# A change to a kernel

A Trainium2 kernel in Tile. Each change is traced through the code before it is run; then its result is given, and at the end why.

## The inputs

From the reference program:

~~~python
D_MODEL = 1024
BATCH = 1
SEQ = 512
DEPTH = 1
CHUNK = 64
N_META = 16
QBLK = 128
SB_HEADS = 8
SB_HEAD_DIM = D_MODEL // SB_HEADS
DF_HEADS = 8
DF_HEAD_DIM = D_MODEL // (2 * DF_HEADS)
SB_W = SB_HEADS * SB_HEAD_DIM
DF_QK_W = DF_HEADS * 2 * DF_HEAD_DIM
DF_V_W = DF_HEADS * 2 * DF_HEAD_DIM
IN_W = 3 * SB_W + 2 * DF_QK_W + DF_V_W
D_FF = -(-(8 * D_MODEL) // (3 * 256)) * 256
EPS = 1e-6
kernel_name = 'hybrid_stickbreak_diffattn_block'
_drawn_inputs = setup_inputs
def setup_inputs(seed: int = 0) -> dict:
    key = jax.random.key(seed)
    ks = jax.random.split(key, 20)
    f32 = jnp.float32
    nrm = lambda k, shape, scale: (jax.random.normal(k, shape, f32) * scale)
    gain = lambda k, shape: 1.0 + 0.05 * jax.random.normal(k, shape, f32)
    return {
        'x': jax.random.normal(ks[0], (BATCH, SEQ, D_MODEL), f32),
        'meta': nrm(ks[1], (N_META, D_MODEL), 1.0),
        'norm_mix_g': gain(ks[2], (DEPTH, D_MODEL)),
        'w_in': nrm(ks[3], (DEPTH, D_MODEL, IN_W), D_MODEL ** -0.5),
        'w_gate': nrm(ks[4], (DEPTH, D_MODEL, 2 * D_MODEL), D_MODEL ** -0.5),
        'b_gate': nrm(ks[5], (DEPTH, 2 * D_MODEL), 0.1),
        'lam_q1': nrm(ks[6], (DEPTH, DF_HEAD_DIM), 0.1),
        'lam_k1': nrm(ks[7], (DEPTH, DF_HEAD_DIM), 0.1),
        'lam_q2': nrm(ks[8], (DEPTH, DF_HEAD_DIM), 0.1),
        'lam_k2': nrm(ks[9], (DEPTH, DF_HEAD_DIM), 0.1),
        'subln_g': gain(ks[10], (DEPTH, 2 * DF_HEAD_DIM)),
        'w_br_sb': nrm(ks[11], (DEPTH, SB_W, D_MODEL), SB_W ** -0.5),
        'w_br_df': nrm(ks[12], (DEPTH, DF_V_W, D_MODEL), DF_V_W ** -0.5),
        'w_out': nrm(ks[13], (DEPTH, D_MODEL, D_MODEL), D_MODEL ** -0.5),
        'norm_ffn_g': gain(ks[14], (DEPTH, D_MODEL)),
        'w_ffn_gate': nrm(ks[15], (DEPTH, D_MODEL, D_FF), D_MODEL ** -0.5),
        'w_ffn_up': nrm(ks[16], (DEPTH, D_MODEL, D_FF), D_MODEL ** -0.5),
        'w_ffn_down': nrm(ks[17], (DEPTH, D_FF, D_MODEL), D_FF ** -0.5),
        'norm_final_g': gain(ks[18], (D_MODEL,)),
    }
def setup_inputs(seed=0):
    import zlib
    import numpy as np
    out = dict(_drawn_inputs(seed))
    spreads = {}
    factors = {'lam_q1': 172.336, 'lam_k2': 200.0, 'lam_k1': 8.0}
    for name, (base, spread) in spreads.items():
        noise = np.random.default_rng([zlib.crc32(name.encode()), seed]).standard_normal(out[name].shape)
        drawn = base * np.exp(spread * noise) if base else spread * noise
        out[name] = __import__('jax').numpy.asarray(drawn.astype(out[name].dtype))
    for name, factor in factors.items():
        out[name] = (out[name] * factor).astype(out[name].dtype)
    return out
~~~

## The kernel

This version passes the check below. Parts that the changes do not touch are left out, as marked.

~~~python
import math
from contextlib import ExitStack
import concourse.bass as bass
import concourse.tile as tile
from concourse import mybir
from concourse.masks import make_identity
from concourse._compat import with_exitstack
F32 = mybir.dt.float32
F32R = mybir.dt.float32r
BF16 = mybir.dt.bfloat16
AF = mybir.ActivationFunctionType
ALU = mybir.AluOpType
AX = mybir.AxisListType
P = 128
D = 1024
SEQ = 512
NM = 16
L = NM + SEQ
KT = D // P
# ... lines 20 to 23 left out
DFF = 2816
NFF = DFF // P
# ... lines 26 to 32 left out
STAGE, READY, START = 5, 3, 4
SEVEN = 2
@with_exitstack
def block_kernel(ctx: ExitStack, tc: tile.TileContext, x, meta, norm_mix_g, w_in, w_gate, b_gate,
                 lam_q1, lam_k1, lam_q2, lam_k2, subln_g, w_br_sb, w_br_df, w_out, norm_ffn_g,
                 w_ffn_gate, w_ffn_up, w_ffn_down, norm_final_g, out):
    nc = tc.nc
    PSUM = bass.MemoryType.PSUM
    w_in, w_gate, w_br_sb, w_br_df, w_out = (w[0].rearrange("(kt p) c -> p kt c", p=P) for w in (w_in, w_gate, w_br_sb, w_br_df, w_out))
    w_fg, w_fu, w_fd = (w[0].rearrange("(kt p) c -> p kt c", p=P) for w in (w_ffn_gate, w_ffn_up, w_ffn_down))
    const = ctx.enter_context(tc.tile_pool(name="const", bufs=1))
    wpool = ctx.enter_context(tc.tile_pool(name="wpool", bufs=4))
    xtp = ctx.enter_context(tc.tile_pool(name="xtp", bufs=1))
    small = ctx.enter_context(tc.tile_pool(name="small", bufs=4))
    ps_z = ctx.enter_context(tc.tile_pool(name="ps_z", bufs=2, space=PSUM))
    ps_mm = ctx.enter_context(tc.tile_pool(name="ps_mm", bufs=4, space=PSUM))
    def mm_tile():
        return ps_mm.tile([P, 512], F32, tag="mm", name="mm")
    def tr_tile():
        return ps_mm.tile([P, 512], F32, tag="mm", name="tr")
    def z_tile():
        return ps_z.tile([P, 2, 512], F32, tag="z", name="z")
    def use_table(name):
        tc.keep_in_program_order(nc.scalar.preload_act_table_set(name))
    LN_EXP = "natural_log_exp_and_others"
    use_table(LN_EXP)
    cast = {}
    def split(hi, lo, src, lo_eng=None, hi_copy=None):
# ... lines 61 to 66 stand in the diff
        stream.append((key, view, c0, 512, k0, k0 + 2))
    for h in range(NH):
        for i in (0, 1, 2) if h < SEVEN else (2, 1, 0):
            cols(("sb", h, i), w_in, i * D + h * P)
        if h > 2:
            rows(("y_sb", h - 3), w_br_sb, (h + 1) % 2 * 512, (h - 3) // 2 * 2)
    for h in range(NH):
        for i in range(3):
            cols(("df", h, i), w_in, (3 + i) * D + h * P)
        if h < 3:
            rows(("y_sb", h + 5), w_br_sb, (h + 1) % 2 * 512, (h + 5) // 2 * 2)
        else:
            rows(("y_df", h - 3), w_br_df, (h + 1) % 2 * 512, (h - 3) // 2 * 2)
    rows(("y_df", 5), w_br_df, 512, 4)
    cols(("gate", 0, 0), w_gate, 0)
    cols(("gate", 1, 0), w_gate, D)
    cols(("gate", 0, 1), w_gate, P)
    cols(("gate", 1, 1), w_gate, D + P)
    for i in range(2):
        rows(("y_df", 6 + i), w_br_df, i * 512, 6)
    for f in range(2, KT):
        for br in range(2):
            cols(("gate", br, f), w_gate, br * D + f * P)
# ... lines 90 to 101 stand in the diff
            ("a22", "t4", 0))
    for w, _, _ in DOWN:
        for k0 in DK:
            if w in raw_at:
                k, c0 = raw_at[w]
# ... lines 107 to 124 stand in the diff
    staged, loaded = [], {}
    fpools = {}
    ops = {}
    def sevens(key):
        return key[0] == "sb" and key[1] >= SEVEN
    def stage_one():
        n = len(staged)
        if n == len(stream):
            return False
        key, view, c0, cw, k0, k1 = stream[n]
        if n >= first_down + 3 and "slots" not in fpools:
            return False
        if key[0] == "fu" and key[1]:
            if "w" not in fpools:
                return False
            st = fpools["w"].tile([P, KT, P], F32, tag="wsu", bufs=2, name="wsu")
        elif sevens(key) and key[2] == 1:
            st = fpools["a"].tile([P, KT, P], F32, tag="wsu", name="wsu")
        else:
            slot = (n - first_down) % 7 - 3 if n >= first_down else -1
            if slot < 0:
                st = wpool.tile([P, 1024 // cw, cw], F32, tag="wst", bufs=3, name="wst")[:, 0:k1 - k0]
# ... lines 147 to 152 stand in the diff
    def stage(upto):
        while len(staged) < upto and stage_one():
            pass
    def parts(n):
        k, _, _, cw, k0, k1 = stream[n]
        loaded[k] = tuple(wpool.tile([P, 1024 // cw, cw], F32R, tag=t, name=t)[:, 0:k1 - k0] for t in ("wh", "wl"))
        return loaded[k]
    def generic(n):
        wh, wl = parts(n)
        split(wh, wl, staged[n], nc.gpsimd if n < 3 else None)
    K1, K2 = slice(0, 4), slice(4, 8)
    def chunk():
        return tuple(wpool.tile([P, KT, P], F32R, tag=t, name=t) for t in ("wh", "wl"))
    def c1(f, g, u, pool, bufs):
        wh, wl = chunk()
        split(wh, wl, g)
        ops[f, "a11"], ops[f, "a12"] = (wh[:, K1], wl[:, K1]), (wh[:, K2], wl[:, K2])
    def c2(f, g, u, pool, bufs):
        s = pool.tile([P, KT, P], F32, tag="s21", bufs=bufs, name="s21")
        nc.vector.tensor_tensor(s[:, K2], u[:, K1], u[:, K2], op=ALU.add)
        nc.vector.tensor_tensor(s[:, K1], s[:, K2], g[:, K1], op=ALU.add)
        wh, wl = chunk()
        split(wh, wl, s)
        ops[f, "s2"], ops[f, "s1"] = (wh[:, K1], wl[:, K1]), (wh[:, K2], wl[:, K2])
        ops[f, "s"] = s
    def c3(f, g, u, pool, bufs):
        nc.vector.tensor_tensor(u[:, K1], g[:, K1], u[:, K1], op=ALU.add)
        wh, wl = chunk()
        split(wh, wl, u)
        ops[f, "s3"], ops[f, "a22"] = (wh[:, K1], wl[:, K1]), (wh[:, K2], wl[:, K2])
    def c4(f, g, u, pool, bufs):
        s = ops[f, "s"]
        nc.vector.tensor_tensor(g[:, K2], s[:, K1], g[:, K2], op=ALU.add)
        wh, wl = chunk()
        split(wh[:, K1], wl[:, K1], g[:, K2])
        ops[f, "s4"] = wh[:, K1], wl[:, K1]
    prep, prep_at = [], {}
    for n in range(START, first_ffn):
        key = stream[n][0]
        fns = [] if sevens(key) else [generic]
        if sevens(key) and key[2] < 2:
            fns = [c1, c2, c3] if key[2] else [generic, c4]
        for fn in fns:
            prep_at[key if fn is generic else (fn, key[0:2])] = len(prep)
            prep.append((fn, n if fn is generic else key[0:2]))
    prepared = {"n": 0}
    def prepare(upto):
        for fn, f in prep[prepared["n"]:upto]:
            at = f if fn is generic else at_of[f + ((2,) if fn is c1 else (1,))]
            stage(at + STAGE - 1)
            if fn is generic:
                fn(f)
            else:
                u = at_of[f + (1,)]
                fn(f, staged[at_of[f + (2,)]], staged[u], fpools["a"], 1)
            prepared["n"] += 1
    def weights(key):
        at = at_of[key]
        if at < START:
            return loaded[key]
        if at >= first_ffn:
            return fpools["down"](key)
        prepare(prep_at[key] + (READY if at < at_of["df", 0, 0] else 2))
        return loaded[key]
    def mm3(ps, pairs, start=True, stop=True, skip=False):
        n = len(pairs)
        for i, (ah, al, bh, bl) in enumerate(pairs):
# ... lines 220 to 222 left out
    def proj(ps, w, act, tok, ks=(0, KT)):
        (wh, wl), (ah, al) = w, act
        mm3(ps, [(wh[:, k], wl[:, k], ah[:, k, tok], al[:, k, tok]) for k in range(*ks)], ks[0] == 0, ks[1] == KT)
    def halves(key, act, tok, evac, by_token=False):
# ... lines 227 to 239 left out
        def second():
            proj(cell["ps"], weights(key), act, tok, (4, KT))
# ... lines 242 to 245 left out
    xtp.tile([P, 48], F32, name="pad_x")
    xT_h = xtp.tile([P, KT, XP], F32R, tag="xT_h", name="xT_h")
    xT_l = xtp.tile([P, KT, XP], F32R, tag="xT_l", name="xT_l")
    xT = (xT_h, xT_l)
    ydram = ctx.enter_context(tc.tile_pool(name="ydram", bufs=1, space=bass.MemoryType.DRAM))
    y_count, y_out = [0], []
    tA = xtp.tile([P, 2, 2, 4, HL], F32R, tag="y_sb", name="tA")
    y_part = {n: [ydram.tile([P, SEQ], F32, name=f"{n}_{f}") for f in range(KT)] for n in ("y_sb", "y_df")}
    mid = ExitStack()
    opool = mid.enter_context(tc.tile_pool(name="opool", bufs=2))
# ... lines 256 to 265 left out
    stage(2)
    for t in range(2, NQ):
        nc.sync.dma_start(xs[:, t], xv[:, t])
    stage(4)
# ... lines 270 to 280 left out
    g_mix, g_ffn, bg = pcol[:, 0:8], pcol[:, 8:16], pcol[:, 16:32]
    def rstd(ss, n=1, scale=1.0 / D, more=None):
        v, r, u = (small.tile([P, n], F32, tag=f"rs_{c}{n}", name="rs", bufs=2 if n == 1 else 1) for c in "vru")
        nc.scalar.activation(r, ss, AF.Ln, scale=scale, bias=eps_t if more is None else more)
        nc.vector.tensor_scalar(v, ss, scale, EPS if more is None else more, op0=ALU.mult, op1=ALU.add)
        nc.scalar.activation(r, r, AF.Exp, scale=-0.5)
        def newton(steps=(0, 1, 2)):
            for i in steps:
                if i == 1:
                    nc.vector.tensor_scalar(u, u, -0.5, 1.5, op0=ALU.mult, op1=ALU.add)
                elif i == 2:
                    nc.vector.tensor_tensor(r, r, u, op=ALU.mult)
                elif n == 1:
# ... lines 294 to 302 left out
    ap_ = att.enter_context(tc.tile_pool(name="att", bufs=1))
# ... lines 304 to 317 left out
    def product(f, w, t, ps, start):
        (wh, wl), (th, tl) = ops[f, w], t
        mm3(ps, [(wh[:, k], wl[:, k], th[:, k], tl[:, k]) for k in range(4)], start, True, True)
    H1, H2 = slice(0, HL), slice(HL, L)
    xsum = {}
    def seven_units(f, vT, k_neg):
# ... lines 324 to 326 left out
        def run(w, t, i, start):
            prepare(prep_at[{"a": c1, "s": c2}[w[0]] if w in ("a11", "a12", "s1", "s2") else c4 if w == "s4" else c3, f] + READY)
            product(f, w, xsum[t], e[i], start)
        def u1():
            e.extend(mm_tile()[:, 0:HL] for _ in range(3))
            qq.extend((pair(), pair()))
            run("a11", "b11", 0, True)
            run("a12", "b21", 1, True)
            with tc.high_priority(offset=EVAC):
                nc.scalar.copy(qq[0][:, 0], e[0])
                nc.vector.tensor_tensor(vT[:, H1], e[1], qq[0][:, 0], op=ALU.add)
        def u2():
            run("s2", "t2", 0, False)
            with tc.high_priority(offset=EVAC):
                nc.scalar.copy(qq[0][:, 1], e[0])
            run("s1", "t1", 2, True)
        def u3():
            run("s3", "t3", 0, False)
            with tc.high_priority(offset=EVAC):
                nc.scalar.copy(qq[1][:, 0], e[0])
                nc.vector.scalar_tensor_tensor(qq[1][:, 1], e[2], -1.0, qq[1][:, 0], op0=ALU.mult, op1=ALU.subtract)
                k_neg(qq[1][:, 1], H2, 1.0)
        def u4():
            run("a22", "t4", 0, False)
            with tc.high_priority(offset=EVAC):
                k_neg(e[0], H1, -1.0)
            run("s4", "b22", 2, False)
            with tc.high_priority(offset=EVAC):
                nc.vector.tensor_tensor(vT[:, H2], e[2], qq[0][:, 1], op=ALU.add)
# ... lines 356 to 362 left out
    def sum_units():
        half = {"b11": (K1, H1), "b12": (K1, H2), "b21": (K2, H1), "b22": (K2, H2)}
        for n in ("b11", "b21", "b22"):
            xsum[n] = tuple(v[:, half[n][0], half[n][1]] for v in xT)
        for i, n in enumerate(("t1", "t2", "t3", "t4")):
            both = (tA, tB["t"])[i // 2]
            xsum[n] = both[:, 0, i % 2], both[:, 1, i % 2]
        sub, add = ALU.subtract, ALU.add
        def steps(ks):
            f = {n: opool.tile([P, 2, HL], F32, tag=f"sg{i % 2}", name="f_" + n) for i, n in enumerate(("t1", "t2", "t3", "t4"))}
            def whole(n, b):
                k, s = half[b]
                k = slice(k.start + ks.start, k.start + ks.stop)
                nc.vector.tensor_tensor(f[n], xT_h[:, k, s].bitcast(F32), xT_l[:, k, s].bitcast(F32), op=add)
            def cut(n, scale=1.0):
                th, tl = (v[:, ks] for v in xsum[n])
                nc.scalar.activation(th, f[n], AF.Copy, scale=scale)
                nc.vector.scalar_tensor_tensor(tl, f[n], scale, th.bitcast(F32), op0=ALU.mult, op1=sub)
            def s1():
                whole("t1", "b11")
                whole("t3", "b12")
                nc.vector.tensor_tensor(f["t1"], f["t1"], f["t3"], op=sub)
                whole("t2", "b22")
                nc.vector.tensor_tensor(f["t3"], f["t2"], f["t3"], op=sub)
                nc.vector.tensor_tensor(f["t2"], f["t1"], f["t2"], op=add)
            def s2():
                whole("t4", "b21")
                nc.vector.tensor_tensor(f["t4"], f["t2"], f["t4"], op=sub)
                cut("t2", -1.0)
                for n in ("t1", "t3", "t4"):
                    cut(n)
            return s1, s2
        return [u for ks in (slice(0, 2), slice(2, 4)) for u in steps(ks)]
    def v_units(key, d):
        vT = d["vT"] = ap_.tile([P, L], F32, tag="vT", bufs=1, name="vT")
        def turn():
# ... lines 399 to 406 left out
            nc.vector.tensor_tensor(vl, pv[:, 0:3], vh.bitcast(F32), op=ALU.subtract)
# ... lines 408 to 414 left out
    def attn_out(blocks, d, lo_rows, banks):
# ... lines 416 to 420 left out
        def turn(j, pt):
# ... lines 422 to 426 left out
            nc.vector.tensor_tensor(a_l[:, c], pt[:, 0:n], a_h[:, c].bitcast(F32), op=ALU.subtract)
        def turn_first():
            for j, pt in enumerate(banks()):
                turn(j, pt)
        def turn_rest():
            p2, pt = banks()
# ... lines 433 to 452 left out
    def sb_units(h):
# ... lines 454 to 459 left out
        def q_evac(ps):
            nc.scalar.activation(qh, ps, AF.Copy, scale=SB_SCALE)
            nc.vector.scalar_tensor_tensor(ql, ps, SB_SCALE, qh.bitcast(F32), op0=ALU.mult, op1=ALU.subtract)
        def k_evac(ps, s, scale):
            nc.scalar.activation(kh[:, s], ps, AF.Copy, scale=scale)
            nc.vector.scalar_tensor_tensor(kl[:, s], ps, scale, kh[:, s].bitcast(F32), op0=ALU.mult, op1=ALU.subtract)
# ... lines 466 to 468 left out
    def sb_head(h, d, o_h, o_l):
# ... lines 470 to 483 left out
        for z, n in ((zA, 416), (zB, HL)):
# ... lines 485 to 488 left out
            nc.scalar.activation(e, e, AF.Exp, scale=-1.0)
            nc.scalar.activation(e, e, AF.Ln, bias=1.0)
            nc.vector.scalar_tensor_tensor(s, zz, 0.0, e, op0=ALU.max, op1=ALU.add)
            sf = s.rearrange("p a b -> p (a b)")
            for a, b in (((0, 144), (144, 416), (416, 832)) if n == 416 else ((0, L),)):
                f = sf[:, a:b][:, ::-1]
                nc.vector.tensor_tensor_scan(f, f, f, 0.0, op0=ALU.add, op1=ALU.bypass)
            nc.vector.tensor_tensor(s, zz, s, op=ALU.subtract)
            nc.scalar.activation(s, s, AF.Exp)
            res.append(sf)
        base = ((0, 0), (0, 144), (0, 416), (1, 0))
        t1, t2, av = attn_out(lambda t, k0, k1: res[base[t][0]][:, base[t][1] + k0:base[t][1] + k1], d, 96,
                              lambda: (lambda z: (z[:, 0], z[:, 1]))(z_tile()))
        yield 4 if h + 1 < SEVEN else 5
        t1()
        yield 1
        t2()
# ... lines 506 to 508 left out
        nc.vector.tensor_tensor(o_l, ps, o_h.bitcast(F32), op=ALU.subtract)
    def df_units(h):
# ... lines 511 to 520 left out
        def q_evac(ps):
            for c in range(2):
                a, b = hs[c], hs[1 - c]
                nc.scalar.activation(q[c][a], ps[a], AF.Copy, scale=DF_SCALE)
                nc.vector.scalar_tensor_tensor(q[c][b], ps[a], DF_SCALE, q[c][a].bitcast(F32),
                                               op0=ALU.mult, op1=ALU.subtract)
        def k_evac(ps, s, scale):
            for c in range(2):
                a = hs[c]
                nc.scalar.activation(k[c][a, 0, s], ps[a], AF.Copy, scale=scale)
                nc.vector.scalar_tensor_tensor(k[c][a, 1, s], ps[a], scale, k[c][a, 0, s].bitcast(F32),
                                               op0=ALU.mult, op1=ALU.subtract)
# ... lines 533 to 537 left out
    def df_head(h, d, o_h, o_l):
# ... lines 539 to 548 left out
        def biased(t, c, zz, po, bb):
            nc.vector.tensor_tensor_reduce(po, zz, bb, scale=1.0, scalar=-3.0e38, op0=ALU.add, op1=ALU.max,
# ... lines 551 to 565 left out
        def maps(t):
# ... lines 567 to 571 left out
            with tc.high_priority(offset=EVAC):
# ... lines 573 to 576 left out
                nc.vector.scalar_tensor_tensor(pr[:, 0], pr[:, 1], rc[:, 1:2], pr[:, 0], op0=ALU.mult, op1=ALU.add)
# ... lines 578 to 580 left out
        if late:
            late.pop(0)()
# ... lines 583 to 588 left out
        t1, t2, av = attn_out(lambda t, k0, k1: prs[t][:, 0, k0:k1], d, 64, lambda: (tr_tile(), tr_tile()))
        yield 3 if h < NH - 1 else 2
        t1()
        yield 1
        t2()
        yield 1
        ps = av()
        of = ap_.tile([P, SEQ], F32, tag="of", name="of")
# ... lines 597 to 599 left out
        nc.scalar.copy(of, ps)
        eng = nc.gpsimd if h < NH - 1 else nc.vector
        eng.tensor_tensor(sq, of, of, op=ALU.mult)
        split(sqh, sql, sq, lo_eng=eng)
        def norm():
# ... lines 605 to 608 left out
            nc.scalar.activation(sq, sq, AF.Exp, scale=-0.5)
            nc.vector.scalar_tensor_tensor(sq, pv, var_max, sq, op0=ALU.is_le, op1=ALU.mult)
            nc.vector.tensor_tensor(of, of, sq, op=ALU.mult)
            nc.scalar.activation(o_h, of, AF.Copy, scale=g_sub)
            nc.vector.scalar_tensor_tensor(o_l, of, g_sub, o_h.bitcast(F32), op0=ALU.mult, op1=ALU.subtract)
        late.append(norm)
    def y_units(name, i, o):
        def unit(fs):
            wh, wl = weights((name, i))
            for f in fs:
                ps = mm_tile()
                cs = slice(f % 4 * P, (f % 4 + 1) * P)
                mm3(ps, [(wh[:, k, cs], wl[:, k, cs], o[0][:, k], o[1][:, k]) for k in range(2)])
                if y_out:
                    ys = y_out[0][:, y_count[0] % KT]
                elif y_count[0] % 2:
# ... lines 625 to 631 left out
                else:
                    nc.gpsimd.dma_start(y_part[name][f], ys, accum_op=ALU.add)
        f0 = i % 2 * 4
        return [lambda: unit((f0, f0 + 1)), lambda: unit((f0 + 2, f0 + 3))]
    def gate(br, f, dst, func):
        def evac(ps):
            nc.scalar.activation(dst, ps, func, bias=bg[:, br * 8 + f:br * 8 + f + 1])
# ... lines 639 to 644 left out
    def df_constants():
        nc.vector.tensor_scalar(g_sub, pcol[:, 32:33], 1.0 - LAM_INIT, None, op0=ALU.mult)
        lam4 = opool.tile([P, 4, 64], F32, tag="sg1", name="lam4")
        for i, v in enumerate((lam_q1, lam_k1, lam_q2, lam_k2)):
# ... lines 649 to 653 left out
        nc.vector.tensor_reduce(ls2, lp, axis=AX.X, op=ALU.add)
        nc.scalar.activation(ls2, ls2, AF.Exp)
        nc.vector.tensor_scalar(nlam, ls2[:, 1:2], ls2[:, 0:1], -LAM_INIT, op0=ALU.subtract, op1=ALU.add)
# ... lines 657 to 665 left out
    order.enter_context(tc.manual_schedule(engines={E.PE, E.DVE, E.Activation}))
    warm = ap_.tile([P, 512], BF16, tag="s21", name="warm")
# ... lines 668 to 673 left out
    def warm_up(n, to=ps_w, w=512):
        for i in range(n):
            nc.tensor.matmul(to[:, 0:w], lhsT=warm_w[i % 2], rhs=warm[:, 0:w], start=True, stop=True)
# ... lines 677 to 683 left out
    def squares(t, a, on_act):
        if a == 0:
            sums[t] = [small.tile([P, 1], F32, tag=f"ss{i}", name="ss", bufs=2) for i in range(2)]
        half, to = xs[:, t, a * 512:(a + 1) * 512], sums[t][a]
        if on_act:
            nc.scalar.activation(junk[0], half, AF.Square, accum_out=to)
        else:
            nc.vector.tensor_tensor_reduce(junk[1], half, half, scale=1.0, scalar=0.0, op0=ALU.mult, op1=ALU.add,
                                           accum_out=to)
        if a == 0:
            nc.vector.tensor_scalar(to, to, 1.0 / D, EPS, op0=ALU.mult, op1=ALU.add)
    def root(t):
        return rstd(sums[t][1], more=sums[t][0])
    def scale_x(t, a, r, on_act=False):
        half = xs[:, t, a * 512:(a + 1) * 512]
        if on_act:
            nc.scalar.activation(half, half, AF.Copy, scale=r)
        else:
            nc.vector.tensor_scalar(half, half, r, None, op0=ALU.mult)
    def turn_x(t):
        for k in range(KT):
            c = k // 4 * 256 + t % 2 * P
            nc.tensor.transpose(tb[k % 4][:, c:c + P], xs[:, t, k * P:(k + 1) * P], ident)
    def evac_x(half, k):
        cs = slice(NM + half * 256, NM + (half + 1) * 256)
        p = tb[k % 4][:, k // 4 * 256:(k // 4 + 1) * 256]
        nc.scalar.activation(xT_h[:, k, cs], p, AF.Copy, scale=g_mix[:, k:k + 1])
        nc.vector.scalar_tensor_tensor(xT_l[:, k, cs], p, g_mix[:, k:k + 1], xT_h[:, k, cs].bitcast(F32),
                                       op0=ALU.mult, op1=ALU.subtract)
    for n in range(START):
        parts(n)
    def split_part(n, a, b, hi=nc.scalar.copy, lo=nc.gpsimd.tensor_tensor):
        wh, wl = loaded[stream[n][0]]
        hi(wh[:, a:b], staged[n][:, a:b])
        lo(wl[:, a:b], staged[n][:, a:b], wh[:, a:b].bitcast(F32), op=ALU.subtract)
# ... lines 719 to 728 left out
    nc.vector.tensor_reduce(ssm, pm[:, 128:256].rearrange("p (m k) -> p m k", k=KT), axis=AX.X, op=ALU.add)
# ... lines 730 to 737 left out
    gm = ap_.tile([P, NM, KT], F32, tag="w2", name="gm")
    nc.gpsimd.tensor_tensor(gm, rm.unsqueeze(2).broadcast_to([P, NM, KT]), g_mix.unsqueeze(1).broadcast_to([P, NM, KT]),
# ... lines 740 to 754 left out
    nc.vector.tensor_tensor(gm, gm, pm[:, 0:P].rearrange("p (m k) -> p m k", k=KT), op=ALU.mult)
# ... lines 756 to 758 left out
    for k in range(6, KT):
        evac_x(0, k)
    units[0]()
    split(xT_h[:, :, 0:NM], xT_l[:, :, 0:NM], gm.rearrange("p m k -> p k m"))
# ... lines 763 to 780 left out
    for k in range(KT):
# ... lines 782 to 785 left out
    stage(5)
# ... lines 787 to 803 left out
    for br in range(2):
        name, head = (("y_sb", sb_head), ("y_df", df_head))[br]
        if br:
            nc.gpsimd.memset(a_s, 0.0)
            y_out.append(xtp.tile([P, KT, SEQ], F32, tag="y_sb", name="y_out"))
        for h in range(NH):
            if (br, h) == (0, 0):
                tB["t"] = opool.tile([P, 2, 2, 4, HL], F32R, tag="y_df", name="tB", bufs=1)
                sums = sum_units()
            if (br, h) == (0, 4):
                df_constants()
            if h % 2 == 0:
                o = [opool.tile([P, 2, SEQ], F32R, tag=t, name=t) for t in ("o_h", "o_l")]
            if h + 1 < NH:
                nd, units, turn = (sb_units, df_units)[br](h + 1)
            elif br == 0:
                nd, units, turn = df_units(0)
            else:
                units, turn = [], None
            more = todo.pop(0) if todo else []
            if turn is None:
                sg0 = [gate_tile(br) for br in range(2)]
                units = more + gate(0, 0, sg0[0], AF.Identity) + gate(1, 0, sg0[1], AF.Identity)
            else:
                units = units + more[0:1] + [turn] + more[1:]
            if (br, h) == (0, 0):
                for i, u in enumerate(sums):
                    units[i] = lambda a=units[i], b=u: (a(), b())
# ... lines 832 to 839 stand in the diff
            if h % 2:
                todo += [y_units(name, h - 1 + i, o) for i in range(2)]
    sg1 = [gate_tile(br) for br in range(2)]
    units = gate(0, 1, sg1[0], AF.Identity) + gate(1, 1, sg1[1], AF.Identity)
    units[0]()
    late.pop(0)()
    for u in units[1:]:
        u()
    for units in todo:
        for u in units:
            u()
    for sg in sg0 + sg1:
        nc.scalar.activation(sg, sg, AF.Sigmoid)
    att.close()
    mgp = mid.enter_context(tc.tile_pool(name="mgp", bufs=1))
    mg_h = mgp.tile([P, KT, SEQ], F32R, name="mg_h")
    mg_l = mgp.tile([P, KT, SEQ], F32R, name="mg_l")
    def y_back(f):
        got = []
        for name in ("y_sb", "y_df"):
            y = mgp.tile([P, SEQ], F32, tag=name, name=name, bufs=2)
            nc.sync.dma_start(y, y_part[name][f])
            got.append(y)
        return got
    ys = [y_back(f) for f in range(2)]
    for f in range(KT):
        sg = (sg0, sg1)[f] if f < 2 else [gate_tile(br) for br in range(2)]
        if f + 2 < KT:
            ys.append(y_back(f + 2))
        for br, y in enumerate(ys[f]):
# ... lines 870 to 875 stand in the diff
    use_table(LN_EXP)
    hres = xtp.tile([P, NQ, D], F32, tag="y_sb", name="hres")
    for t in range(NQ):
        nc.gpsimd.dma_start(hres[:, t], xv[:, t])
    ssq = [small.tile([P, 2], F32, tag=f"ssq{t}", bufs=2, name="ssq") for t in range(NQ)]
    def accumulate(pool, name, act, nk, half, tail, done, banks):
        if banks == "z":
            zt = [z_tile() for _ in range(2)]
            acc = [zt[t // 2][:, t % 2] for t in range(NQ)]
        else:
            acc = [mm_tile() for _ in range(NQ)]
        def step(k, t):
            ah, al = act(half, k)
            wh, wl = weights((name, half, k // 2 * 2))
            q = slice(t * P, (t + 1) * P)
            mm3(acc[t], [(ah[:, q], al[:, q], wh[:, k % 2], wl[:, k % 2])], k == 0, k == nk - 1)
        cs = slice(half * 512, (half + 1) * 512)
        for k in range(nk - tail):
            for t in range(NQ):
                step(k, t)
        for t in range(NQ):
            for k in range(nk - tail, nk):
                step(k, t)
            nc.vector.tensor_tensor(hres[:, t, cs], hres[:, t, cs], acc[t], op=ALU.add)
            sq = pool.tile([P, 512], F32, tag="y_sb", bufs=2, name="sq")
            s0, s1 = ssq[t][:, 0:1], ssq[t][:, 1:2]
            nc.scalar.activation(sq, hres[:, t, cs], AF.Square, accum_out=(s1 if half else s0))
            if half == 0:
                nc.vector.tensor_scalar(s0, s0, 1.0 / D, EPS, op0=ALU.mult, op1=ALU.add)
            done(t)
    hT_h, hT_l = (xtp.tile([P, NM + KT * SEQ], F32R, tag=t, name=n)[:, NM:].rearrange("p (k t) -> p k t", t=SEQ)
# ... lines 907 to 910 left out
    tp = tp_ctx.enter_context(tc.tile_pool(name="tp", bufs=1, side="right"))
    tsum = {n: tuple(tp.tile([P, 4, 256], F32R, name=f"{n}_{c}") for c in "hl") for n in ("t1", "t2", "t4")}
    tsum["t3"] = tuple(v[:, K1, T2] for v in hT)
    for n, k, t in (("b11", K1, T1), ("b21", K2, T1), ("b22", K2, T2)):
        tsum[n] = tuple(v[:, k, t] for v in hT)
    hn = opool.tile([P, NQ, D], F32, tag="y_df", name="hn", bufs=1)
    bf = [[opool.tile([P, 4, 256], F32, tag=t, name="bf") for _ in range(2)] for t in ("o_h", "o_l")]
    def normed(t):
        r = rstd(ssq[t][:, 1:2], more=ssq[t][:, 0:1])()
        nc.vector.tensor_scalar(hn[:, t], hres[:, t], r, None, op0=ALU.mult)
    def turned(tp_):
        cs = slice(tp_ * 256, (tp_ + 1) * 256)
        banks = [z_tile() for _ in range(2)]
        for k in range(0, KT, 2):
            pt = banks[k // 4][:, k // 2 % 2]
            for i in range(2):
                for t in range(2):
                    nc.tensor.transpose(pt[:, (2 * i + t) * P:(2 * i + t + 1) * P],
                                        hn[:, 2 * tp_ + t, (k + i) * P:(k + i + 1) * P], ident)
            for i in range(2):
                g = g_ffn[:, k + i:k + i + 1]
                p = pt[:, i * 256:(i + 1) * 256]
                nc.scalar.activation(hT_h[:, k + i, cs], p, AF.Copy, scale=g)
# ... lines 934 to 953 stand in the diff
        if t == 2:
            turned(0)
    def merged(half, k):
        return mg_h[:, k], mg_l[:, k]
    accumulate(mgp, "out", merged, KT, 0, 0, lambda t: None, "z")
    accumulate(mgp, "out", merged, KT, 1, 6, done, "mm")
    early = [mm_tile(), mm_tile()]
    for ps, key in zip(early, (("fg", 0), ("fu", 0))):
        proj(ps[:, 0:256], weights(key), hT, slice(0, 256))
    bank = {}
    def rows_of(f):
        return f, staged[at_of["fg", f]], staged[at_of["fu", f]] if len(staged) > at_of["fu", f] else None, fpools.get("w"), 2
    def first(f):
# ... lines 967 to 973 stand in the diff
        proj(ps[:, 256:512], weights(key), hT, slice(256, 512))
    block_sums()
    use_table("silu_and_others")
    mid.close()
    with tc.tile_pool(name="ffn", bufs=1) as fp:
        aT = fp.tile([P, NFF, SEQ], F32, name="aT")
        gF = fp.tile([P, D], F32, name="gF")
        nc.gpsimd.dma_start(gF, norm_final_g.rearrange("(o d) -> o d", o=1).broadcast_to([P, D]))
        inner = ExitStack()
        fw = inner.enter_context(tc.tile_pool(name="ffw", bufs=1))
        fpools["w"] = fw
        jobs = [(c1, 2), (c2, 1), (c3, 1), (c4, 1)]
        for f in range(2, NFF):
            jobs += [(c2, f), (c3, f)] + [(c1, f + 1)] * (f + 1 < NFF) + [(c4, f)]
        jobs += [(generic, n) for n in range(first_down, len(stream))]
# ... lines 989 to 994 stand in the diff
                    stage(f + 3)
                fn(*((f,) if fn is generic else rows_of(f)))
                if fn is c4:
                    stage(at_of["fu", f] + 6)
            made["n"] = max(made["n"], upto)
        def at_job(fn, f):
            return jobs.index((fn, f))
        def quarter(name, bufs=2):
            return fw.tile([P, 256], F32, tag=name, bufs=bufs, name=name)
        def first_out(f):
            e1, e2 = bank[f]
            sg = fw.tile([P, SEQ], F32, tag="sg", bufs=2, name="sg")
            bank[f] = e1, e2, z_tile()[:, 0, 0:256], sg
            with tc.high_priority(offset=EVAC):
                q1 = quarter("q1")
                nc.scalar.copy(q1, e1)
                nc.vector.tensor_tensor(sg[:, T1], e2, q1, op=ALU.add)
            nc.scalar.activation(sg[:, T1], sg[:, T1], AF.Silu)
        def second(f):
            e1, e2, e3, sg = bank[f]
            qx, qy = quarter("qx"), quarter("qy")
            product(f, "s2", tsum["t2"], e1, False)
            with tc.high_priority(offset=EVAC):
                nc.scalar.copy(qx, e1)
            ready(at_job(c3, f) + 2)
            product(f, "s1", tsum["t1"], e3, True)
            product(f, "s3", tsum["t3"], e1, False)
            with tc.high_priority(offset=EVAC):
                nc.scalar.copy(qy, e1)
                nc.vector.tensor_tensor(qy, e3, qy, op=ALU.add)
            return qx, qy
        def third(f, qx, qy):
            e1, e2, e3, sg = bank[f]
            product(f, "a22", tsum["t4"], e1, False)
            with tc.high_priority(offset=EVAC):
                nc.vector.scalar_tensor_tensor(aT[:, f, T1], e1, -1.0, sg[:, T1], op0=ALU.mult, op1=ALU.mult)
            product(f, "s4", tsum["b22"], e3, False)
            with tc.high_priority(offset=EVAC):
                nc.vector.tensor_tensor(sg[:, T2], e3, qx, op=ALU.add)
# ... lines 1034 to 1043 left out
        order_of = [(w, b, e, k0) for w, b, e in DOWN for k0 in DK]
        pair = {"b11": (0, T1), "b21": (NK, T1), "b22": (NK, T2), "t1": (0, T1), "t3": (0, T2), "t4": (NK, T1)}
        part = {}
        def block(b, k0):
            n = min(2, NK - k0)
            if b == "t2":
                return part["t2"][:, k0:k0 + n]
            k, cs = pair[b]
            return aT[:, k + k0:k + k0 + n, cs]
        def act_parts(upto):
            for i in range(len(acts), min(len(order_of), upto)):
                _, b, _, k0 = order_of[i]
                n = min(2, NK - k0)
                pool, tag, bufs = ((dw, "da", 4), (fw, ("wsu", "s21")[i % 2], 2))[i % 8 < 4]
                a = pool.tile([P, 2, 2, 256], F32R, tag=tag, bufs=bufs, name="da")
                src, sign = block(b, k0), -1.0 if b == "t2" else 1.0
                nc.scalar.activation(a[:, 0, 0:n], src, AF.Copy, scale=sign)
                nc.vector.scalar_tensor_tensor(a[:, 1, 0:n], src, sign, a[:, 0, 0:n].bitcast(F32), op0=ALU.mult, op1=ALU.subtract)
                acts.append(a)
        def token_sum(name, k0):
            b11, b12, b21, b22 = block("t1", k0), block("t3", k0), block("b21", k0), block("b22", k0)
            to, x, y, op = {"t1": (b11, b11, b12, ALU.subtract), "t2": (block("t2", k0), b11, b22, ALU.add),
                            "t3": (b12, b22, b12, ALU.subtract), "t4": (b21, block("t2", k0), b21, ALU.subtract)}[name]
            nc.vector.tensor_tensor(to, x, y, op=op)
        for f in range(1, NFF):
            ready(at_job(c2, f) + 3)
            rest = second(f)
            if 1 < f < NFF - 1:
                ready(at_job(c1, f + 1) + 2)
                first(f + 1)
                first_out(f + 1)
            if f == NFF - 1:
                act_parts(3)
            third(f, *rest)
# ... lines 1078 to 1083 stand in the diff
            ready(jobs.index((generic, at_of[key])) + READY)
            stage(at_of[key] + READY + 6)
            return loaded[key]
        fpools["down"] = down_weights
        fpools["slots"] = xtp.tile([P, NM + KT * SEQ], F32, tag="xT_l", name="slots")[:, NM:].rearrange(
            "p (a b c) -> p a b c", a=4, b=2)
        part["t2"] = xtp.tile([P, NM + KT * SEQ], F32, tag="xT_h", name="t2f")[:, NM:NM + NK * 256].rearrange(
            "p (k t) -> p k t", t=256)
        ov = out[0].rearrange("(t p) d -> p t d", p=P)
        def finish(t):
            r = rstd(ssq[t][:, 1:2], more=ssq[t][:, 0:1])()
            o = outs[t]
            nc.vector.tensor_scalar(o[:, 0:512], o[:, 0:512], r, None, op0=ALU.mult)
            nc.sync.dma_start(ov[:, t, 0:512], o[:, 0:512])
            nc.scalar.activation(o[:, 512:D], o[:, 512:D], AF.Copy, scale=r)
            nc.sync.dma_start(ov[:, t, 512:D], o[:, 512:D])
        outs = {}
        ssq = [small.tile([P, 2], F32, tag=f"ssq{t}", bufs=2, name="ssq") for t in range(NQ)]
        D1, D2 = slice(0, 512), slice(512, D)
        def to_res(t, cs, ps, op):
            nc.vector.tensor_tensor(hres[:, t, cs], hres[:, t, cs], ps, op=op)
        def summed(t, cs):
            sq = dw.tile([P, 512], F32, tag="y_sb", bufs=2, name="sq")[:, 0:cs.stop - cs.start]
            s0, s1 = ssq[t][:, 0:1], ssq[t][:, 1:2]
            nc.scalar.activation(sq, hres[:, t, cs], AF.Square, accum_out=(s1 if cs.start else s0))
            if cs.start == 0:
                nc.vector.tensor_scalar(s0, s0, 1.0 / D, EPS, op0=ALU.mult, op1=ALU.add)
            elif cs.stop < D:
                nc.vector.scalar_tensor_tensor(s0, s1, 1.0 / D, s0, op0=ALU.mult, op1=ALU.add)
# ... lines 1113 to 1120 left out
        add, sub = ALU.add, ALU.subtract
        todo = [(n, k0) for n in ("t1", "t2", "t3", "t4") for k0 in DK]
        def step(i, j, t, c0=0, c1=512, start=False, stop=False):
            w, b, e, k0 = order_of[i]
            act_parts(i + 3)
            wh, wl = weights(("down", w, k0))
            a, q = acts[i], slice(t * P, (t + 1) * P)
            ps = extra if c0 else acc[e][t]
            mm3(ps[:, c0:c1], [(a[:, 0, j, q], a[:, 1, j, q], wh[:, j, c0:c1], wl[:, j, c0:c1])], start, stop, True)
        fresh = {0: 0, 1: 1, 2: 2}
        for ph, (w, b, e) in enumerate(DOWN):
            i0 = ph * len(DK)
            steps = [(i0 + k // 2, k % 2) for k in range(NK)]
            tail = 6 if ph == 6 else 3
            first_k = (lambda k: k == 0) if fresh[e] == ph else (lambda k: False)
            for k in range(0, NK - tail, 2):
                i = i0 + k // 2
                while todo and len(todo) > 24 - i / 1.55:
                    token_sum(*todo.pop(0))
                for t in range(2):
                    for j in range(min(2, NK - tail - k)):
# ... lines 1142 to 1146 left out
            for t in range(2):
                for c0, c1 in ((0, 256), (256, 512)) if ph == 6 and t else ((0, 512),):
                    for k, (i, j) in enumerate(steps[NK - tail:]):
                        if t == 0 and j == 0:
                            while todo and len(todo) > 24 - i / 1.55:
                                token_sum(*todo.pop(0))
                        step(i, j, t, c0, c1, stop=k == tail - 1)
                    ps = extra if c0 else acc[e][t]
                    cs = slice(512 + c0, 512 + c1)
                    if w == "a12":
                        to_res(t, D1, acc[0][t], add)
                        to_res(t, D1, ps, add)
                        summed(t, D1)
                    elif w == "s1":
                        to_res(2 + t, D2, ps, sub)
                    elif w == "s2":
                        to_res(2 + t, D1, ps, add)
                    elif w == "s4":
                        to_res(2 + t, D1, ps, add)
                        summed(2 + t, D1)
                    elif w == "s3":
                        with tc.high_priority(offset=EVAC):
                            to_res(2 + t, D2, ps, sub)
                            if t:
                                to_res(t, slice(768, D), ps[:, 256:512], sub)
# ... lines 1172 to 1174 left out
                    elif w == "a22":
                        to_res(t, cs, ps[:, c0:c1], sub)
                        summed(t, cs)
                        gained(t, cs)
                        if c1 == 512:
# ... lines 1180 to 1184 left out
def kernel(**inputs):
# ... lines 1186 to 1192 left out
    for name in _INS:
        a = _np.ascontiguousarray(inputs[name])
        arrays[f"in_{name}_dram"] = a
        args.append(nc.dram_tensor(f"in_{name}_dram", a.shape, _mybir.dt.from_np(a.dtype), kind="ExternalInput").ap())
    for i, (shape, dtype) in enumerate(_OUTS):
        dt = _mybir.dt.from_np(_np.dtype(dtype))
        args.append(nc.dram_tensor(f"out_{i}_dram", shape, dt, kind="ExternalOutput").ap())
# ... lines 1200 to 1204 left out
~~~

## The check

Each version is built for the chip and then run in the instruction-level simulator with its race detector on. The run must end, and the outputs must be finite and agree with the reference within bounds. A version can fail by a data race, a semaphore race, a deadlock, NaN or inf, wrong values, a read of memory that it has not written, or a refusal by the build. The simulator fills memory that was never written with NaN and refuses most reads of bytes that still belong to an earlier tile. Tile gives a tile its slot at its first write; tiles of one tag take their slots in the order in which the code first writes them, while other ready work may be reordered; a deadlock over slots is found when the kernel is built.

## Change 1, to the kernel above

~~~diff
--- before.py
+++ after.py
@@ -61,6 +61,7 @@
         cast["last"] = (hi_copy or nc.scalar.copy)(hi, src)
         (lo_eng or nc.vector).tensor_tensor(lo, src, hi.bitcast(F32), op=ALU.subtract)
     stream = []
+    sums_dram = ctx.enter_context(tc.tile_pool(name="sums_dram", bufs=1, space=bass.MemoryType.DRAM))
     def cols(key, view, c0):
         stream.append((key, view, c0, P, 0, KT))
     def rows(key, view, c0, k0):
@@ -90,12 +91,20 @@
     for half in range(2):
         for k0 in range(0, KT, 2):
             rows(("out", half, k0), w_out, half * 512, k0)
-    for f in range(NFF):
-        cols(("fg", f), w_fg, f * P)
-        cols(("fu", f), w_fu, f * P)
+    ff_sum = {n: sums_dram.tile([P, 8, 512], F32, name=f"ff_{n}") for n in ("s21", "s34")}
+    ff_order = [("fg", 0), ("fu", 0), ("fg", 1), ("fg", 2), ("fb", 1), ("fc", 1), ("fd", 1)]
+    for f in range(2, 5):
+        ff_order += [("fb", f), ("fc", f), ("fg", f + 1), ("fd", f)]
+    ff_order += [("fu", 5)] + [(n, f) for f in range(6, NFF) for n in ("fg", "fu")]
+    for n, f in ff_order:
+        if n == "fc":
+            stream.append(((n, f), [(ff_sum["s34"], (f - 1) * P, 0, 4), (w_fu, f * P, 4, 8)], 0, P, 0, KT))
+        elif n == "fd":
+            stream.append(((n, f), ff_sum["s34"], (f - 1) * P, P, 4, KT))
+        else:
+            cols((n, f), *{"fg": (w_fg, f * P), "fu": (w_fu, f * P), "fb": (ff_sum["s21"], (f - 1) * P)}[n])
     NK = NFF // 2
     DK = range(0, NK, 2)
-    sums_dram = ctx.enter_context(tc.tile_pool(name="sums_dram", bufs=1, space=bass.MemoryType.DRAM))
     w_sum = {(n, k0): sums_dram.tile([P, 2, 512], F32, name=f"d{n}_{k0}") for n in ("s1", "s2", "s3", "s4") for k0 in DK}
     raw_at = {"a11": (0, 0), "a12": (NK, 0), "a21": (0, 512), "a22": (NK, 512)}
     DOWN = (("a11", "b11", 0), ("a12", "b21", 1), ("s1", "t1", 2), ("s2", "t2", 0), ("s4", "b22", 2), ("s3", "t3", 0),
@@ -107,18 +116,33 @@
                 stream.append((("down", w, k0), w_fd, c0, 512, k + k0, k + min(k0 + 2, NK)))
             else:
                 stream.append((("down", w, k0), w_sum[w, k0], 0, 512, 0, min(2, NK - k0)))
+    def summed_in(dst, src, add):
+        kw = dict(accum_op=ALU.add, max_dma_last_dim=2048) if add else {}
+        paced = mybir.DependencyInfo(mybir.DependencyClass.Sync, mybir.DependencyReason.DATA)
+        tc.add_manual_dep(nc.gpsimd.dma_start(dst, src, **kw).ins, cast["last"].ins.name, paced)
+    def sum_jobs(raw, kept, ks):
+        return [lambda to=to, of=of, k0=k0, i=i: summed_in(kept(to, k0), (raw if of[0] == "a" else kept)(of, k0), i > 3)
+                for i, (to, of) in enumerate((("s1", "a21"), ("s2", "a11"), ("s3", "a21"), ("s4", "a12"),
+                                              ("s1", "a22"), ("s3", "a11"), ("s2", "s1"), ("s4", "s2")))
+                for k0 in ks]
     def raw_down(w, k0):
         k, c0 = raw_at[w]
         return w_fd[:, k + k0:k + min(k0 + 2, NK), c0:c0 + 512]
-    def sum_job(to, of, k0, add):
-        src = raw_down(of, k0) if of in raw_at else w_sum[of, k0][:, 0:min(2, NK - k0)]
-        dst = w_sum[to, k0][:, 0:min(2, NK - k0)]
-        kw = dict(accum_op=ALU.add, max_dma_last_dim=2048) if add else {}
-        paced = mybir.DependencyInfo(mybir.DependencyClass.Sync, mybir.DependencyReason.DATA)
-        tc.add_manual_dep(nc.gpsimd.dma_start(dst, src, **kw).ins, cast["last"].ins.name, paced)
-    background = [(to, of, k0, i > 3) for i, (to, of) in enumerate(
-        (("s1", "a21"), ("s2", "a11"), ("s3", "a21"), ("s4", "a12"), ("s1", "a22"), ("s3", "a11"), ("s2", "s1"), ("s4", "s2")))
-        for k0 in DK]
+    SUM8 = {"s2": ("s21", 0), "s1": ("s21", 4), "s3": ("s34", 0), "s4": ("s34", 4)}
+    def raw_ff(w, k0):
+        v, k = {"a11": (w_fg, 0), "a12": (w_fg, 4), "a21": (w_fu, 0), "a22": (w_fu, 4)}[w]
+        return v[:, k + k0:k + k0 + 2, P:P + 512]
+    def kept_ff(w, k0):
+        n, k = SUM8[w]
+        return ff_sum[n][:, k + k0:k + k0 + 2]
+    ff_jobs = sum_jobs(raw_ff, kept_ff, (0, 2))
+    background = sum_jobs(raw_down, lambda w, k0: w_sum[w, k0][:, 0:min(2, NK - k0)], DK)
+    background = background[:-len(DK) * 8] + ff_jobs + background[-len(DK) * 8:]
+    ticks = [0]
+    def tick(every=2):
+        ticks[0] += 1
+        if background and ticks[0] % every == 0:
+            background.pop(0)()
     at_of = {c[0]: n for n, c in enumerate(stream)}
     first_ffn = at_of["fg", 1]
     first_down = at_of["down", "a11", 0]
@@ -147,6 +171,10 @@
             else:
                 st = fpools["slots"][:, slot, 0:k1 - k0]
         staged.append(st)
+        if isinstance(view, list):
+            for v, c, a, b in view:
+                nc.sync.dma_start(st[:, a:b], v[:, a:b, c:c + cw])
+            return True
         for a, b in ((0, 4), (4, 8)) if n < 2 else ((0, k1 - k0),):
             nc.sync.dma_start(st[:, a:b], view[:, k0 + a:k0 + b, c0:c0 + cw])
         return True
@@ -832,8 +860,7 @@
             for n in head(h, d, o[0][:, h % 2], o[1][:, h % 2]):
                 for _ in range(min(n, len(units))):
                     units.pop(0)()
-                    if background:
-                        sum_job(*background.pop(0))
+                    tick()
             for u in units:
                 u()
             d = nd
@@ -870,6 +897,7 @@
             if f > 1:
                 for u in gate(br, f, sg[br], AF.Sigmoid):
                     u()
+                    tick()
             nc.gpsimd.tensor_tensor(sg[br], sg[br], y, op=ALU.mult)
         nc.vector.tensor_tensor(sg[0], sg[0], sg[1], op=ALU.add)
         split(mg_h[:, f], mg_l[:, f], sg[0])
@@ -934,20 +962,22 @@
                 nc.vector.scalar_tensor_tensor(hT_l[:, k + i, cs], p, g, hT_h[:, k + i, cs].bitcast(F32),
                                                op0=ALU.mult, op1=ALU.subtract)
         for k in range(KT):
-            nc.scalar.activation(bf[k // 4][tp_][:, k % 4], banks[k // 4][:, k // 2 % 2, k % 2 * 256:(k % 2 + 1) * 256],
-                                 AF.Copy, scale=g_ffn[:, k:k + 1])
+            p = banks[k // 4][:, k // 2 % 2, k % 2 * 256:(k % 2 + 1) * 256]
+            if tp_ == 0:
+                nc.scalar.activation(bf[k // 4][0][:, k % 4], p, AF.Copy, scale=g_ffn[:, k:k + 1])
+            else:
+                x, y = (bf[0][0], bf[0][1]) if k < 4 else (bf[0][1], bf[1][1])
+                nc.vector.scalar_tensor_tensor(y[:, k % 4], p, g_ffn[:, k:k + 1], x[:, k % 4], op0=ALU.mult, op1=ALU.subtract)
     def block_sums():
         (b11, b12), (b21, b22) = bf
         sub, add = ALU.subtract, ALU.add
-        nc.vector.tensor_tensor(b11, b11, b12, op=sub)
-        split(*tsum["t1"], b11)
-        nc.vector.tensor_tensor(b12, b22, b12, op=sub)
-        nc.vector.tensor_tensor(b22, b11, b22, op=add)
-        th, tl = tsum["t2"]
-        nc.scalar.activation(th, b22, AF.Copy, scale=-1.0)
-        nc.vector.scalar_tensor_tensor(tl, b22, -1.0, th.bitcast(F32), op0=ALU.mult, op1=sub)
+        for n, v in (("t1", b12), ("t2", b22)):
+            th, tl = tsum[n]
+            nc.scalar.activation(th, v, AF.Copy, scale=-1.0)
+            nc.vector.scalar_tensor_tensor(tl, v, -1.0, th.bitcast(F32), op0=ALU.mult, op1=sub)
+        nc.vector.tensor_tensor(b11, b22, b11, op=sub)
         nc.vector.tensor_tensor(b21, b22, b21, op=sub)
-        for n, v in (("t3", b12), ("t4", b21)):
+        for n, v in (("t3", b11), ("t4", b21)):
             split(*tsum[n], v)
     def done(t):
         normed(t)
@@ -967,7 +997,16 @@
         bank[f] = [mm_tile()[:, 0:256], mm_tile()[:, 0:256]]
         product(f, "a11", tsum["b11"], bank[f][0], True)
         product(f, "a12", tsum["b21"], bank[f][1], True)
-    c1(*rows_of(1))
+    FIRST = {c1: ("fg", ("a11", "a12")), c2: ("fb", ("s2", "s1")), c3: ("fc", ("s3", "a22")), c4: ("fd", ("s4",))}
+    def made_of(fn, f):
+        name, ws = FIRST[fn]
+        n = at_of[name, f]
+        stage(n + STAGE - 1)
+        generic(n)
+        wh, wl = loaded[name, f]
+        for w, k in zip(ws, (K1, K2)):
+            ops[f, w] = wh[:, k], wl[:, k]
+    made_of(c1, 1)
     turned(1)
     first(1)
     for ps, key in zip(early, (("fg", 0), ("fu", 0))):
@@ -989,6 +1028,9 @@
         made = {"n": 0}
         def ready(upto):
             for fn, f in jobs[made["n"]:upto]:
+                if fn is not generic and f < 5:
+                    made_of(fn, f)
+                    continue
                 if fn is not generic:
                     stage(at_of["fu", f] + 1)
                 else:
@@ -1078,6 +1120,9 @@
             if f == NFF - 1:
                 use_table(LN_EXP)
             ready(at_job(c4, f) + 2)
+            tick(1)
+            tick(1)
+        assert not background
         tp_ctx.close()
         dw = inner.enter_context(tc.tile_pool(name="dw", bufs=1, reuse_waits="tile"))
         def down_weights(key):
~~~

### Trace

1. Hunks in order.
- `sums_dram` (DRAM pool) is opened earlier.
- The FFN stream is reordered for f = 1..4, with new keys `fb`, `fc`, `fd` reading two new DRAM tiles `ff_sum` [128, 8, 512]. `fu` 1..4 leave the stream.
- `sum_job` becomes `summed_in`/`sum_jobs`, with 16 new GpSimd DMAs and the counter `tick`.
- `stage_one` gets a two-source load into `wst`.
- The attention loop pops one job per two units.
- The gate loop ticks.
- `turned` and `block_sums`: new arithmetic on `bf` (tags `o_h`, `o_l`), with VectorE reading the `z` banks.
- `made_of` replaces `c1(*rows_of(1))`; tags `wst`, `wh`, `wl`.
- `ready` uses `made_of` for f < 5.
- Two ticks per FFN trip, then `assert not background`.

2. Job count. NFF = 22, NK = 11, DK = 0, 2, .., 10, so there are 8 × 6 = 48 down jobs. `background[:-48]` is empty, so the list is 16 ff jobs followed by 48 down jobs. Can the assert fire? The removed pop was the only consumer of 48 jobs whose results the down phase reads, so attention runs at least 48 units through that loop. At `every=2` that gives at least 24 jobs. The FFN loop runs f = 1..21 with two `tick(1)` each, room for 42 jobs. 24 + 42 = 66 ≥ 64 before counting the gate ticks, so the list empties.

3. Who writes `ff_sum` before its first read? The 16 ff jobs are traced by tick 32, inside attention. The first weight load that reads it is `fb` 1, staged from `prepare` of `fu` 0: `stage(at + 4)` covers `fg` 1, `fg` 2, `fb` 1, long after attention. Jobs i = 0..3 are plain copies with k0 = 0, 2: s2 fills `s21` rows 0:4, s1 rows 4:8, s3 fills `s34` rows 0:4, s4 rows 4:8, all 512 columns. Every byte is copied before `i > 3` accumulates onto it.

4. Values of the sums. The old code gave s1 = u[K1] + u[K2], s2 = s1 + g[K1], s3 = g[K1] + u[K1], s4 = s2 + g[K2]. `raw_ff` maps a11 = g[K1], a12 = g[K2], a21 = u[K1], a22 = u[K2]. The jobs give s1 = a21 + a22, s3 = a21 + a11, s2 = a11 + s1, s4 = a12 + s2, with s1 complete (i = 4) before i = 6 and s2 before i = 7. Source columns 128:640 are f = 1..4. Readers take `(f - 1) * P`: 0 for f = 1, 384:512 for f = 4. The lambdas bind `to`, `of`, `k0`, `i` as defaults. All four sums agree.

5. Order of those DMAs. The Trainium skill, "DMA: Bandwidth & Descriptors", states that one queue does not order two DMAs and that an accumulating DMA beside another access of the same bytes loses writes. Here each destination, and the source of i = 6 and of i = 7, is a slice of a pool tile, so the write-after-write on s2 (i = 1, then 6) and the read of s1 (i = 4, then 6) are tracked dependencies that get semaphore waits. At i = 6 the source rows 4:6 and destination rows 0:2 of `s21` share no byte. The accumulate is issued by `nc.gpsimd`, the engine that page requires for it.

6. Loads. `fb`: rows 0:8 of `s21`, split by `FIRST[c2]` as s2 = K1, s1 = K2, matching `SUM8`. `fc`: `st[:, 0:4]` from `s34` rows 0:4 (s3) and `st[:, 4:8]` from `w_fu` rows 4:8 at `f * P` (a22); all 8 rows are written. `fd`: k0 = 4, k1 = 8, so `st` is `[:, 0:4]` and reads `view[:, 4:8]` (s4). `parts` also cuts `[:, 0:4]`, and `zip(("s4",), (K1, K2))` takes K1 only, so no unwritten row is split or read.

7. Slots of `wst` (3). Stream order `fg1, fg2, fb1, fc1, fd1, fb2, fc2, fg3, fd2` equals `c1 1` plus the job order. `made_of` at index n stages up to n + 3, whose slot is freed by the split of n, and that split reads only load n, issued earlier on the Sync queue. The first call precedes `fpools["w"]`, but reaches only `fc1`; the blocking key is `fu5`.
At the hand-over, `c3 4` stages `fg5, fd4, fu5`. `c1 5` reads `fg5`, which lives until `c4 5`. `c4 4` stages `fg6, fu6`: live `wst` tiles are `fg5, fd4, fg6`, three, and `wsu` holds `fu5, fu6`, two. After `c4 5`, `stage(at_of["fu", 5] + 6)` adds `fg7, fu7, fg8` into the slots of `fd4`, `fg5` and `fu5`, all read out by then. No cycle forms.

8. Slots of `wh`/`wl` (4). Each old job took one `chunk()` pair; each `made_of` takes one pair of the same 4096 bytes through `parts`, at the same point in `ready`. The lifetime pattern is unaltered. `at_of["fu", f]` no longer exists for f = 1..4; the `continue` skips its printed uses, and `rows_of` is reached only for f ≥ 5. Lines 1034 to 1043 are left out.

9. Token sums. `turned(0)` writes `bf[0][0]` = b11 and `bf[1][0]` = b21. The instruction form is (in0 × scalar) − in1, as in the `hT_l` line. In `turned(1)`, k = 0..3 write `bf[0][1]` = b12 − b11 = X. Then k = 4..7 write `bf[1][1]` = b22 − X = b11 − b12 + b22 = Y, reading row `k % 4` of X written four instructions earlier, a tracked dependency.
Old values: t1 = b11 − b12, t2 = −(t1 + b22), t3 = b22 − b12, t4 = t1 + b22 − b21. New values: t1 = −X, t2 = −Y, t3 = Y − b11 = b22 − b12, t4 = Y − b21. All four match; t3 carries a few more fp32 roundings.

10. Legality there. The new VectorE instruction has one PSUM tensor input, an SBUF pointer scalar and an SBUF second input, all from partition 0. The Trainium skill, "PSUM — Partial Sum Buffer", allows one PSUM tensor input and warns of two engines on one bank. ScalarE's `hT_h` reads and these VectorE reads fall in the same `z` tile, where same-bank pairs of engines are serialised by the framework. First writes per tag stay `bf[i][0]` then `bf[i][1]`, two slots each.

11. Late down jobs. `w_sum` is now finished later, in the gate loop. `n >= first_down + 3 and "slots" not in fpools` stops staging at three raw a11 entries, and the first `w_sum` reader is `first_down + 12`, traced after the assert. Each paced DMA waits on an already traced cast, which does not depend on it. SBUF and PSUM allocations do not grow.

12. Weighing. No fault was found in counts, coverage, slots or algebra. The riskiest new access is the load of `fb` 1 and `fc` 1 from `ff_sum`, closed by the line that puts `ff_jobs` at the head of `background`, so that all 16 are traced before the load. Second is the accumulate within one DRAM tile, closed by the disjoint offsets in `SUM8`. The version is expected to pass.

Verdict before the run: it passes the check (chance of passing: 85 in 100).

### Result

The version passed the check.

## Why change 1 passed

A near version deadlocked:

~~~text
DeadlockException: Deadlock detected!
Tile slots_9685 (needed by I-9696, InstDMACopy from kernel.py::176) is waiting for a slot of tag 'xT_l' of pool 'xtp' (bufs=1); all of that tag's slots are held by hT_l_6479.
Tile wst_7060 (needed by I-7061, InstDMACopy from kernel.py::176) is waiting for a slot of tag 'wst' (without tag= or offset=, a tile's tag is its name) of pool 'wpool' (bufs=3); all of that tag's slots are held by wst_6690, wst_6852, wst_6907.
Tile wsu_7627 (needed by I-7628, InstDMACopy from kernel.py::176) is waiting for a slot of tag 'wsu' (without tag= or offset=, a tile's tag is its name) of pool 'ffw' (bufs=2); all of that tag's slots are held by wsu_7444, wsu_7573.
[cut]
~~~

From that version to this one:

~~~diff
--- before.py
+++ after.py
@@ -93,12 +93,15 @@
             rows(("out", half, k0), w_out, half * 512, k0)
     ff_sum = {n: sums_dram.tile([P, 8, 512], F32, name=f"ff_{n}") for n in ("s21", "s34")}
-    for f in range(NFF):
-        cols(("fg", f), w_fg, f * P)
-        if 0 < f < 5:
-            cols(("fb", f), ff_sum["s21"], (f - 1) * P)
-            stream.append((("fc", f), [(ff_sum["s34"], (f - 1) * P, 0, 4), (w_fu, f * P, 4, 8)], 0, P, 0, KT))
-            stream.append((("fd", f), ff_sum["s34"], (f - 1) * P, P, 4, KT))
+    ff_order = [("fg", 0), ("fu", 0), ("fg", 1), ("fg", 2), ("fb", 1), ("fc", 1), ("fd", 1)]
+    for f in range(2, 5):
+        ff_order += [("fb", f), ("fc", f), ("fg", f + 1), ("fd", f)]
+    ff_order += [("fu", 5)] + [(n, f) for f in range(6, NFF) for n in ("fg", "fu")]
+    for n, f in ff_order:
+        if n == "fc":
+            stream.append(((n, f), [(ff_sum["s34"], (f - 1) * P, 0, 4), (w_fu, f * P, 4, 8)], 0, P, 0, KT))
+        elif n == "fd":
+            stream.append(((n, f), ff_sum["s34"], (f - 1) * P, P, 4, KT))
         else:
-            cols(("fu", f), w_fu, f * P)
+            cols((n, f), *{"fg": (w_fg, f * P), "fu": (w_fu, f * P), "fb": (ff_sum["s21"], (f - 1) * P)}[n])
     NK = NFF // 2
     DK = range(0, NK, 2)
~~~

The weak place is the tag `wst`, with `bufs=3`. The deciding rule is partly the check's own: tiles of one tag are first written in code order. With it goes that a slot returns only after its tile's last read. So the load order in `stream` must fit the order in which `jobs` consumes it.

`jobs` runs `c1 2, c2 1, c3 1, c4 1` and then, from f = 2, `c2 f, c3 f, c1 f+1, c4 f`. `ff_order` loads `fg 2, fb 1, fc 1, fd 1` and then `fb, fc, fg f+1, fd` in that order, so for f < 5 each `made_of` splits the oldest unsplit tile, and a later `wst` load can take its slot.

The near version loaded `fg, fb, fc, fd` per f. Its first job, `(c1, 2)`, needs `fg` 2, which stands behind `fb` 1, `fc` 1 and `fd` 1. Those three take all three `wst` slots, and their splits are `(c2, 1), (c3, 1), (c4, 1)`, traced after `(c1, 2)`. Each of those splits follows the split of `fg` 2 in the write order of tag `wh`, which closes the cycle. That fits the message: `wst_7060` waits on `wst_6690, wst_6852, wst_6907`. They are likely `fg` 2 and those three; the message names no keys. The `wsu` and `xT_l` waits are likely later loads stuck behind it. Placing `("fg", 2)` before `("fb", 1)` removes the cycle.

On a chip. No chip run of this version is shown, and a pass in the simulator leaves that open.

The trace in hindsight. The forecast was right. Step 7 decided it, by matching stream order to job order. Its "`fg7, fu7, fg8` into the slots of `fd4`, `fg5` and `fu5`, all read out by then" holds as a set, not as pairs in that order: the pairing is `fg7`/`fd4`, `fu7`/`fu5`, `fg8`/`fg5`. One sentence of step 7 is inexact: `c3 4` newly stages only `fu5`, because `fg5` was staged by `c4 3` and `fd4` by `c2 4`; the live tiles it goes on to count are right. Step 12 ranked the `ff_sum` reads first, not the slots. Step 2's 48 units and step 8 rested partly on left-out lines; the build passing `assert not background` settles the count.

To carry over. When a change alters which loads share a pool tag with few slots, list the load order beside the order of the consumers, and count the tiles written but not yet read for the last time at each consumer against `bufs`.
